# A change to a kernel

A Trainium2 kernel in Tile for eight cores. Each change is traced through the code before it is run; then its result is given, and at the end why.

## The inputs

From the reference program:

~~~python
D_MODEL = 1024
BATCH = 1
SEQ = 1024
DEPTH = 2
N_A_LAYERS = DEPTH // 2
N_B_LAYERS = DEPTH - N_A_LAYERS
RET_HEADS = 4
RET_QK_DIM = 256
RET_V_DIM = 512
RET_WIDTH = RET_HEADS * RET_V_DIM
RET_QK_WIDTH = RET_HEADS * RET_QK_DIM
RET_CHUNK = 128
ROPE_BASE = 10000.0
SB_HEADS = 8
SB_QK_DIM = 128
SB_V_DIM = 256
SB_QK_WIDTH = SB_HEADS * SB_QK_DIM
SB_WIDTH = SB_HEADS * SB_V_DIM
SB_BLOCK = 128
EPS = 1e-6
kernel_name = "yoco_retention_stickbreaking_hybrid"
_drawn_inputs = setup_float32
def setup_float32(seed: int = 0) -> dict:
    key = jax.random.key(0)
    ks = jax.random.split(key, 12)
    d = D_MODEL
    ret_in_cols = 2 * RET_QK_WIDTH + 2 * RET_WIDTH
    sb_in_cols = SB_QK_WIDTH + SB_WIDTH
    kv_cols = SB_QK_WIDTH + SB_WIDTH
    def gain(k, shape):
        return 1.0 + 0.02 * jax.random.normal(k, shape, jnp.float32)
    def dense(k, shape, fan_in):
        return jax.random.normal(k, shape, jnp.float32) * (fan_in ** -0.5)
    return {
        "x": jax.random.normal(ks[0], (BATCH, SEQ, d), jnp.float32),
        "ret_norm_pre": gain(ks[1], (N_A_LAYERS, d)),
        "ret_w_in": dense(ks[2], (N_A_LAYERS, d, ret_in_cols), d),
        "ret_w_out": dense(ks[3], (N_A_LAYERS, RET_WIDTH, d), RET_WIDTH),
        "ret_norm_post": gain(ks[4], (N_A_LAYERS, d)),
        "kv_norm": gain(ks[5], (d,)),
        "w_kv": dense(ks[6], (d, kv_cols), d),
        "sb_norm_pre": gain(ks[7], (N_B_LAYERS, d)),
        "sb_w_in": dense(ks[8], (N_B_LAYERS, d, sb_in_cols), d),
        "sb_w_out": dense(ks[9], (N_B_LAYERS, SB_WIDTH, d), SB_WIDTH),
        "sb_norm_post": gain(ks[10], (N_B_LAYERS, d)),
    }
def setup_float32(seed=0):
    import zlib
    import numpy as np
    out = dict(_drawn_inputs(seed))
    spreads = {}
    factors = {'ret_norm_post': 3.309, 'kv_norm': 4.223, 'sb_norm_pre': 4.375, 'sb_norm_post': 5.052}
    for name, (base, spread) in spreads.items():
        noise = np.random.default_rng([zlib.crc32(name.encode()), seed]).standard_normal(out[name].shape)
        drawn = base * np.exp(spread * noise) if base else spread * noise
        out[name] = __import__('jax').numpy.asarray(drawn.astype(out[name].dtype))
    for name, factor in factors.items():
        out[name] = (out[name] * factor).astype(out[name].dtype)
    return out
def setup_inputs():
    return {k: jnp.asarray(v).astype(jnp.bfloat16) for k, v in setup_float32(0).items()}
~~~

## The kernel

This version passes the check below. Lines that stand in the diff are not repeated here, as marked.

~~~python
import math
import numpy as np
import concourse.bass as bass
from concourse import mybir
from concourse.libnrt import (
    TRN2_NUM_CORES_PER_NODE,
    PhysicalAddress,
    get_dma_mask_from_physical,
    logical_to_physical_core_id,
)
from concourse.kernels.custom_comms.operand import DstId, remote_transfer
AF = mybir.ActivationFunctionType
ALU = mybir.AluOpType
BF = mybir.dt.bfloat16
F32 = mybir.dt.float32
F16 = mybir.dt.float16
ET = mybir.EngineType
GROUPS = [list(range(8))]
EPS = 1e-6
def _h(a):
    return np.ascontiguousarray(a).astype(np.float16)
def input_shard_spec():
    return {}
def p2p(arm, sem, moves):
    c = arm.logical % 8
    me = arm.pa.phys
    todo = []
    for n, (d, src, dst) in enumerate(moves(c)):
        to = logical_to_physical_core_id(arm.logical - c + d, arm.node_id_4, trn_type="TRN2")
        todo.append((bin(get_dma_mask_from_physical(me, to)).count("1"), n, to, src, dst))
    each = 16 // len(todo)
    if sum(t[0] < 16 for t in todo) * each > 8:
        each //= 2
    taken, out = 0, []
    for _, _, to, src, dst in sorted(todo, key=lambda t: t[:2]):
        free = get_dma_mask_from_physical(me, to) & ~taken
        mask = sum(1 << e for e in [e for e in range(16) if free >> e & 1][:each])
        taken |= mask
        pa = PhysicalAddress.from_phys(to)
        out.append(remote_transfer(dst_ids=[DstId(rid=pa.rid, pnc=pa.pnc)], dma_engine_mask=mask, remote_sem=sem, src=src, dst=dst))
    return out
def kernel(tc, ins, outs):
    nc = tc.nc
    x_d = ins["x"][0]
    w_in = ins["ret_w_in"][0].rearrange("(k p) n -> p k n", p=128)
    w_out = ins["ret_w_out"][0].rearrange("(k p) n -> p k n", p=128)
    w_kv = ins["w_kv"].rearrange("(k p) n -> p k n", p=128)
    s_in = ins["sb_w_in"][0].rearrange("(k p) n -> p k n", p=128)
    inv = (1.0 / (10000.0 ** (np.arange(128, dtype=np.float32) / 128.0))).astype(np.float32)
    eye = np.eye(128, dtype=np.float32)
    jj, ii = np.meshgrid(np.arange(128), np.arange(128), indexing="ij")
# ... lines 52 to 58 stand in the diff
        pos = (128 * (2 * np.arange(4)[:, None] + par) + np.arange(128)[None, :]).reshape(-1)
        ang = inv[:, None] * pos[None, :].astype(np.float32)
        tab[c, :, 0] = 0.25 * np.cos(ang)
        tab[c, :, 1] = 0.25 * np.sin(ang)
        lg = np.log1p(-(2.0 ** (-5.0 - hd)))
        for n, shift in enumerate((0, 128 * (2 * par - 1))):
            dd = (256 * np.arange(4)[:, None] + shift + np.arange(128)[None, :]).reshape(1, -1) - np.arange(128)[:, None]
            tab[c, :, 2 + n] = np.where(dd >= 0, np.exp(lg * np.maximum(dd, 0)), 0.0)
    tab_d = nc.inline_tensor(_h(tab), name="c_tab")
    pid = nc.sync.partition_id()
    par = (pid >> 1) & 1
    hd = ((pid >> 2) & 1) * 2 + (pid & 1)
    with (
        tc.sbuf_pool(name="cst", bufs=1) as cp,
        tc.sbuf_pool(name="big", bufs=12) as bigp,
        tc.sbuf_pool(name="wk", bufs=1) as wp,
        tc.sbuf_pool(name="rot", bufs=2) as rp,
        tc.sbuf_pool(name="sm", bufs=4) as sp,
        tc.psum_pool(name="mm", bufs=5) as mmp,
        tc.psum_pool(name="tp", bufs=3) as tpp,
        tc.manual_schedule(engines={ET.PE, ET.DVE, ET.Activation, ET.Pool, ET.SP}),
    ):
        def mm_tile():
# ... lines 82 to 90 stand in the diff
        xT = bigp.tile([128, 8, 512], F16, name="xT", tag="big")
        for b in range(4):
            nc.sync.dma_start(out=x_sb[:, b, :], in_=x_d[bass.ds(par * 128 + 256 * b, 128), :])
        nc.sync.dma_start(out=gr[1][:], in_=ins["kv_norm"].rearrange("(a p) -> a p", p=128))
        nc.sync.dma_start(out=gr[2][:], in_=ins["sb_norm_pre"][0].rearrange("(a p) -> a p", p=128))
        wqk = bigp.tile([128, 2, 8, 256], BF, name="wqk", tag="big")
        nc.sync.dma_start(out=wqk[:, 1], in_=w_in[:, :, bass.ds(hd * 256 + 1024, 256)])
        tab = wp.tile([128, 4, 512], F16, name="tab")
        nc.sync.dma_start(out=tab[:], in_=tab_d[bass.ds(pid, 1)][0])
        wv = bigp.tile([128, 8, 512], BF, name="wv", tag="big")
        nc.sync.dma_start(out=wv[:], in_=w_in[:, :, bass.ds(hd * 512 + 2048, 512)])
# ... lines 102 to 113 stand in the diff
        nc.vector.memset(mhalf[:], -0.5)
        zeros = cp.tile([128, 1], F32, name="zeros")
# ... lines 116 to 125 stand in the diff
        for _ in range(5):
            nc.tensor.matmul(wps[:], lhsT=wrm[:, 0:128], rhs=wrm[:], start=True, stop=True)
        identb = cp.tile([128, 128], BF, name="identb")
        nc.vector.tensor_copy(identb[:], ident)
        id32 = cp.tile([8, 8], F32, name="id32")
        nc.vector.tensor_copy(id32[:], cst[0:8, 0:8])
        gT = cp.tile([128, 24], F32, name="gT")
        def gain(n):
            grh = cp.tile([8, 128], F32, name=f"grh{n}")
            nc.vector.tensor_copy(grh[:], gr[n][:])
            gps = mm_tile()
            nc.tensor.matmul(gps[:, 0:8], lhsT=grh[:], rhs=id32[:], start=True, stop=True)
            nc.vector.tensor_copy(gT[:, 8 * n:8 * n + 8], gps[:, 0:8])
        ssq = cp.tile([128, 4], F32, name="ssq")
        rx = cp.tile([128, 4], F32, name="rx")
        gain(0)
        def x_square(b, eng):
            if eng == "act":
                junk = rp.tile([128, 1024], F16, name="junk")
                nc.scalar.activation(junk[:], x_sb[:, b, :], AF.Square, accum_out=ssq[:, b:b + 1])
            else:
                t2 = rp.tile([128, 1024], F16, name="junkd", tag="t2")
                nc.vector.tensor_tensor_reduce(out=t2[:], in0=x_sb[:, b, :], in1=x_sb[:, b, :], scale=1.0, scalar=0.0, op0=ALU.mult, op1=ALU.add, accum_out=ssq[:, b:b + 1])
        for b in range(4):
            s = slice(b * 128, (b + 1) * 128)
            tp = tp_tile(BF)
            for k in range(8):
                nc.tensor.transpose(tp[:, k, :], x_sb[:, b, k * 128:(k + 1) * 128], identb[:])
            nc.vector.tensor_tensor(xT[:, 0:5, s], tp[:, 0:5], gT[:, 0:5].unsqueeze(2).to_broadcast([128, 5, 128]), op=ALU.mult)
            for k in range(5, 8):
                nc.scalar.activation(xT[:, k, s], tp[:, k, :], AF.Copy, scale=gT[:, k:k + 1])
        for b in range(4):
            x_square(b, ("act", "dve")[b % 2])
        def proj(n):
            out = []
            for m in range(2):
                ps = mm_tile()
                for k in range(8):
                    nc.tensor.matmul(ps[:], lhsT=wqk[:, n, k, m * 128:(m + 1) * 128], rhs=xT[:, k, :], start=(k == 0), stop=(k == 7))
                out.append(ps)
            return out
        def rope(dst, ps):
            parts = []
            for m in range(2):
                for f in range(2):
                    a = rp.tile([128, 512], F16, name=f"r{m}{f}")
                    nc.vector.tensor_tensor(a[:], ps[m][:], csr[:, f, :], op=ALU.mult)
                    parts.append(a)
            nc.vector.tensor_tensor(dst[:, 0, :], parts[0][:], parts[3][:], op=ALU.subtract)
            nc.vector.tensor_tensor(dst[:, 1, :], parts[1][:], parts[2][:], op=ALU.add)
        for _ in range(2):
            nc.tensor.matmul(wps[:], lhsT=wrm[:, 0:128], rhs=wrm[:], start=True, stop=True)
        kps = proj(1)
        kT = [wp.tile([128, 2, 512], F16, name=f"kT{n}", tag=f"kT{n}") for n in range(2)]
        vS = [wp.tile([128, 4, 512], F16, name=f"vS{n}", tag=f"vS{n}") for n in range(2)]
        qT = wp.tile([128, 2, 512], F16, name="qT", tag="qT")
        def v_proj(b):
            ps = mm_tile()
            for k in range(8):
                nc.tensor.matmul(ps[:], lhsT=xT[:, k, b * 128:(b + 1) * 128], rhs=wv[:, k, :], start=(k == 0), stop=(k == 7))
            nc.scalar.activation(vS[0][:, b, :], ps[:], AF.Copy, scale=rx[:, b:b + 1])
        rsqrt(rx[:], ssq[:], 4, 1.0 / 1024)
        diag = wp.tile([128, 4, 128], F32, name="diag", tag="ysA")
        nc.vector.tensor_tensor(diag[:], ident.unsqueeze(1).to_broadcast([128, 4, 128]), rx[:].unsqueeze(2).to_broadcast([128, 4, 128]), op=ALU.mult)
        v_proj(0)
        rps = mm_tile()
        nc.tensor.matmul(rps[:], lhsT=ones[:], rhs=diag[:].rearrange("p a b -> p (a b)"), start=True, stop=True)
        csr = wp.tile([128, 2, 512], F32, name="csr", tag="csr")
        for m in range(2):
            nc.vector.tensor_tensor(csr[:, m, :], rps[:], tab[:, m, :], op=ALU.mult)
        rope(kT[0], kps)
        for b in range(1, 4):
            v_proj(b)
        gain(1)
        gain(2)
        with tc.collective(replica_groups=GROUPS, shared_outs=[kT[1][:], vS[1][:]], sems=3) as cc:
            passed = cc.remote_sem_update_broadcast(cc.sems[2]).ins
            for n, t in enumerate((kT, vS)):
                for arm in tc.SwitchCoreId([ET.Pool], n=TRN2_NUM_CORES_PER_NODE):
                    cc.remote_dma_fused(p2p(arm, cc.sems[n].sem, lambda c: [(c ^ 2, t[0][:], t[1][:])]))
            for n, t in enumerate((kT, vS)):
                cc.wait_inc(cc.sems[n], 16, acquire=[t[1][:]])
            cc.wait_inc(cc.sems[2], passed.remote_sem_inc(), acquire=[kT[1][:]])
        wkv = bigp.tile([128, 8, 512], BF, name="wkv", tag="big")
        nc.gpsimd.memset(wkv[0:1, 0, 0:1], 0.0)
        nc.sync.dma_start(out=wkv[:, :, 0:128], in_=s_in[:, :, bass.ds(pid * 128, 128)])
        nc.sync.dma_start(out=wkv[:, :, 128:256], in_=w_kv[:, :, bass.ds(pid * 128, 128)])
# ... lines 213 to 230 stand in the diff
            for k in range(8):
                nc.tensor.matmul(ps[:], lhsT=xT[:, k, b * 128:(b + 1) * 128], rhs=wg[:, k, :], start=(k == 0), stop=(k == 7))
                if hook and k == 4:
                    hook()
            nc.scalar.activation(sg[:, b, :], ps[:], AF.Silu, scale=rx[:, b:b + 1])
        rope(qT, proj(0))
        wkv_h = wkv[:].bitcast(F16)
        wg2_h = wg2[:].bitcast(F16)
        gate_a(0)
        for k in range(8):
            nc.scalar.activation(wkv_h[:, k, 0:128], wkv[:, k, 0:128], AF.Copy, scale=gT[:, 16 + k:17 + k])
        ST = [[wp.tile([128, (4 - j) * 128], F16, name=f"ST{n}{j}") for j in range(4)] for n in range(2)]
        for j in range(4):
            for n in range(2):
                ps = mm_tile()
                W = (4 - j) * 128
                for m in range(2):
                    nc.tensor.matmul(ps[:, 0:W], lhsT=kT[n][:, m, j * 128:(j + 1) * 128], rhs=qT[:, m, j * 128:512], start=(m == 0), stop=(m == 1))
                nc.vector.tensor_tensor(ST[n][j][:], ps[:, 0:W], tab[:, 2 + n, 0:W], op=ALU.mult)
        ogs, ogTs, gn, mvs, rstd = {}, {}, {}, {}, {}
        def retain(b):
            ps = mm_tile()
            for j in range(b + 1):
                for n in range(2):
                    nc.tensor.matmul(ps[:], lhsT=ST[n][j][:, (b - j) * 128:(b - j + 1) * 128], rhs=vS[n][:, j, :], start=(j + n == 0), stop=(j == b and n == 1))
            gn[b] = ps
        def gn_stats(b):
            st = sp.tile([128, 6], F32, name="st")
            mvs[b] = sp.tile([128, 2], F32, name="mv")
            nc.vector.bn_stats(st[:], gn[b][:])
            nc.vector.bn_aggr(mvs[b][:], st[:])
        def gn_gate(b):
            mv = mvs[b]
            ogs[b] = rp.tile([128, 512], F16, name="og", tag="r01")
            nc.vector.scalar_tensor_tensor(ogs[b][:], gn[b][:], mv[:, 0:1], sg[:, b, :], op0=ALU.subtract, op1=ALU.mult)
            rstd[b] = sp.tile([128, 1], F32, name="rstd")
            rsqrt(rstd[b][:], mv[:, 1:2], 1, 1.0)
        ysn = [wp.tile([128, 2, 1024], F16, name=f"ysn{a}", tag=("ysA", "ysB")[a]) for a in range(2)]
        def og_transpose(b):
            tp = tp_tile()
            for k in range(4):
                nc.tensor.transpose(tp[:, k, :], ogs[b][:, k * 128:(k + 1) * 128], ident)
            ogTs[b] = rp.tile([128, 4, 128], F16, name="ogT", tag="r10")
            nc.scalar.copy(ogTs[b][:], tp[:, 0:4, :])
        def out_a(b, c):
            ps = mm_tile()
            for k in range(4):
                nc.tensor.matmul(ps[:], lhsT=ogTs[b][:, k, :], rhs=wo[:, k, c * 512:(c + 1) * 512], start=(k == 0), stop=(k == 3))
            o = ysn[b // 2][:, b % 2, c * 512:(c + 1) * 512]
            if c or b > 1:
# ... lines 281 to 348 stand in the diff
            return inc
        def wait_u(cc, sems, a, inc):
            for g in range(2):
                cc.wait_inc(sems[g], inc, acquire=[uA[a][:, 4 * g:4 * g + 4]])
        retain(0)
        gn_stats(0)
        gn_gate(0)
        retain(1)
        gn_stats(1)
        gate_a(1, lambda: og_transpose(0))
        gn_gate(1)
        out_a(0, 0)
        og_transpose(1)
# ... lines 362 to 376 stand in the diff
        for k in range(8):
            nc.vector.tensor_scalar(wg2_h[:, k, :], wg2[:, k, :], gT[:, 16 + k:17 + k], None, op0=ALU.mult)
# ... lines 379 to 411 stand in the diff
        v2 = wp.tile([128, 8, 256], F16, name="v2", tag="vS0")
        def proj_b(a, parts):
            s = slice(a * 512, (a + 1) * 512)
            ps = {n: mm_tile() for n in parts}
            for k in range(8):
                for n in parts:
                    w = wkv_h[:, k, n * 128:(n + 1) * 128] if n < 2 else wg2_h[:, k, (n - 2) * 128:(n - 1) * 128]
                    nc.tensor.matmul(ps[n][:], lhsT=w, rhs=uA[a][:, k, :], start=(k == 0), stop=(k == 7))
            return ps
        def qk_b(a, ps):
            s = slice(a * 512, (a + 1) * 512)
            nc.scalar.copy(q2[:, s], ps[0][:])
            nc.scalar.copy(k2[:, s], ps[1][:])
        def gate_b(a, ps):
            s = slice(a * 512, (a + 1) * 512)
            for e in range(2):
                sig = rp.tile([128, 512], F16, name="sig", tag="r10")
                nc.scalar.activation(sig[:], ps[2 + e][:], AF.Sigmoid)
                nc.vector.tensor_tensor(sgT[:, e, s], ps[2 + e][:], sig[:], op=ALU.mult)
        def v2_proj(t):
            ps = mm_tile()
            for u in range(2):
                for k in range(8):
                    nc.tensor.matmul(ps[:, u * 256:(u + 1) * 256], lhsT=uA[t // 4][:, k, (t + u) % 4 * 128:((t + u) % 4 + 1) * 128], rhs=wkv_h[:, k, 256:512], start=(k == 0), stop=(k == 7))
            nc.scalar.copy(v2[:, t:t + 2, :], ps[:].rearrange("p (u f) -> p u f", u=2))
        scl = -1.0 / math.sqrt(128.0)
        nP, wS, oS, ysrc, wTs = {}, {}, {}, {}, {}
        ybr = [bigp.tile([128, 4, 1024], F16, name=f"ybr{a}", tag="big") for a in range(2)]
        def sb_scores(i):
            W = (i + 1) * 128
            if i in (7, 6, 5, 4, 3):
                nP[i] = bigp.tile([128, 2, 1024], F32, name="nP", tag="big")[:]
            elif i == 2:
                low = bigp.tile([128, 2, 1024], F32, name="nP", tag="big")
                nP[2], nP[1], nP[0] = low[:, :, 0:384], low[:, :, 384:640], low[:, :, 640:768]
            for lo in reversed(range(0, W, 512)):
                hi = min(lo + 512, W)
                ps = mm_tile()
                nc.tensor.matmul(ps[:, 0:hi - lo], lhsT=q2[:, i * 128:(i + 1) * 128], rhs=k2[:, lo:hi], start=True, stop=(hi != W))
                if hi == W:
                    nc.tensor.matmul(ps[:, hi - lo - 128:hi - lo], lhsT=ident, rhs=smask, start=False, stop=True)
                nc.scalar.activation(nP[i][:, 0, lo:hi], ps[:, 0:hi - lo], AF.Sigmoid, scale=scl)
        def sb_weights(i, cut=0):
            W = (i + 1) * 128
            n, P = nP[i][:, 0], nP[i][:, 1]
            rev = slice(W - 1, None, -1)
            nc.vector.tensor_tensor_scan(P[:, rev], data0=n[:, rev], data1=zeros[:].to_broadcast([128, W]), initial=1.0, op0=ALU.mult, op1=ALU.add)
            if i < 4:
                w = wp.tile([128, W], F16, name=f"w{i}", tag=f"ST0{3 - i}")
            else:
                w = rp.tile([128, 1024], F16, name="w", tag="w")
            wS[i] = w
            nc.vector.memset(w[:, W - 1:W], 0.0)
            nc.vector.tensor_tensor(w[:, cut:W - 1], P[:, cut + 1:W], P[:, cut:W - 1], op=ALU.subtract)
            if cut:
                nc.gpsimd.tensor_tensor(w[:, 0:cut], P[:, 1:cut + 1], P[:, 0:cut], op=ALU.subtract)
        def sb_transpose(i):
            w = wS[i]
            tp = tp_tile()
            for j in range(i, -1, -1):
                nc.tensor.transpose(tp[:, j, :], w[:, j * 128:(j + 1) * 128], ident)
            wTs[i] = rp.tile([128, 8, 128], F16, name="wT", tag="wT")
            nc.scalar.copy(wTs[i][:, 0:i + 1, :], tp[:, 0:i + 1, :])
        def sb_out(i):
            ps = mm_tile()
            for e in range(2):
                for j in range(i + 1):
                    nc.tensor.matmul(ps[:, e * 128:(e + 1) * 128], lhsT=v2[:, j, e * 128:(e + 1) * 128], rhs=wTs[i][:, j, :], start=(j == 0), stop=(j == i))
            oS[i] = rp.tile([128, 2, 128], F16, name="ogt")
            nc.vector.tensor_tensor(oS[i][:], ps[:, 0:256].rearrange("p (e t) -> p e t", e=2), sgT[:, :, i * 128:(i + 1) * 128], op=ALU.mult)
        def sb_y(i):
            if i in (3, 1, 7, 5):
                ysrc[i // 2] = wp.tile([128, 2, 1024], F16, name="ysrc", tag=("ysA", "ysB")[i // 2 % 2])
            ys = ysrc[i // 2]
            for c in range(2):
                ps = mm_tile()
                for e in range(2):
# ... lines 489 to 557 stand in the diff
            sb_weights(1)
            sb_transpose(2)
            sb_weights(0)
            qk = proj_b(1, (0, 1))
            sb_out(3)
            sb_out(2)
            qk_b(1, qk)
            sb_transpose(1)
            sb_transpose(0)
            sb_y(3)
            inc = send_block(3)
            sb_scores(7)
            sb_out(1)
            sb_y(2)
            send_block(2)
            sb_out(0)
            sb_y(1)
            send_block(1)
            ps = proj_b(1, (2, 3))
            sb_weights(7)
            h_rows(1)
            sb_y(0)
            send_block(0)
            send_residual(cc, cc.sems[11])
            sb_scores(6)
            gate_b(1, ps)
            sb_weights(6)
            v2_proj(4)
# ... lines 586 to 592 stand in the diff
            sb_weights(5)
            sb_transpose(6)
            sb_out(7)
            sb_weights(4)
            sb_out(6)
            sb_y(7)
            send_block(7)
            sb_transpose(5)
            sb_y(6)
            send_block(6)
            sb_out(5)
            sb_transpose(4)
            sb_y(5)
            send_block(5)
            sb_out(4)
            ps = sum_rows((7, 6))
# ... lines 609 to 612 stand in the diff
~~~

## The check

Each version is built for the chip and then run in the instruction-level simulator with its race detector on. The run must end, and the outputs must be finite and agree with the reference within bounds. A version can fail by a data race, a semaphore race, a deadlock, NaN or inf, wrong values, a read of memory that it has not written, or a refusal by the build. The simulator fills memory that was never written with NaN and refuses most reads of bytes that still belong to an earlier tile. Tile gives a tile its slot at its first write; tiles of one tag take their slots in the order in which the code first writes them, while other ready work may be reordered; a deadlock over slots is found when the kernel is built. The race detector takes semaphore waits and drains, with what follows from them, as order. Queue order serves between TensorE's matmuls and transposes, except in the row-tile case below; on another engine it does not order a compute instruction's write after an earlier compute instruction's read, whatever the distance. It also counts as data races, when nothing orders them, two engines on one PSUM bank and 32-partition quadrant, reads included; two matmuls from different row tiles of one tiling mode into one bank and quadrant; and two Pool instructions in which different Q7 cores both read or both write the same 16 partitions, the cores being counted from each operand's start partition. A wait on an engine's compute instruction covers its earlier compute instructions. Most reads of SBUF or PSUM bytes last written under another tensor's name are refused, padding included.

## Change 1, to the kernel above

~~~diff
--- before.py
+++ after.py
@@ -52,7 +52,9 @@
     sb_mask = np.where(ii >= jj, -60000.0, 0.0)
     pick = np.zeros((128, 240), np.float32)
     pick[np.arange(128), 112 + np.arange(128) % 16] = 1.0
-    cst_d = nc.inline_tensor(_h(np.concatenate([eye, sb_mask, pick], 1)), name="c_cst")
+    pick2 = np.zeros((128, 192), np.float32)
+    pick2[np.arange(128), 64 + np.arange(128) % 64] = 1.0
+    cst_d = nc.inline_tensor(_h(np.concatenate([eye, sb_mask, pick, pick2], 1)), name="c_cst")
     tab = np.zeros((8, 128, 4, 512), np.float32)
     for c in range(8):
         par, hd = c >> 1 & 1, 2 * (c >> 2) + (c & 1)
@@ -82,9 +84,9 @@
             return mmp.tile([128, 512], F32, name="mm")
         def tp_tile(dt=F16):
             return tpp.tile([128, 8, 128], dt, name="tp", tag="tp")
-        cst = cp.tile([128, 496], F16, name="cst")
+        cst = cp.tile([128, 688], F16, name="cst")
         nc.scalar.dma_start(out=cst[:], in_=cst_d[:, :])
-        ident, smask, pick = cst[:, 0:128], cst[:, 128:256], cst[:, 256:496]
+        ident, smask, pick, pick2 = cst[:, 0:128], cst[:, 128:256], cst[:, 256:496], cst[:, 496:688]
         gr = [cp.tile([8, 128], BF, name=f"gr{n}") for n in range(3)]
         nc.scalar.dma_start(out=gr[0][:], in_=ins["ret_norm_pre"][0].rearrange("(a p) -> a p", p=128))
         x_sb = bigp.tile([128, 4, 1024], BF, name="x_sb", tag="big")
@@ -102,12 +104,13 @@
         nc.sync.dma_start(out=wqk[:, 0], in_=w_in[:, :, bass.ds(hd * 256, 256)])
         wg = bigp.tile([128, 8, 512], BF, name="wg", tag="big")
         nc.sync.dma_start(out=wg[:], in_=w_in[:, :, bass.ds(hd * 512 + 4096, 512)])
-        x_own = wp.tile([128, 1024], BF, name="x_own")
+        x_own = wp.tile([128, 2, 512], BF, name="x_own")
         for a in range(2):
-            nc.sync.dma_start(out=x_own[64 * a:64 * a + 64, :], in_=x_d[bass.ds(pid * 64 + 512 * a, 64), :])
+            for cc in range(2):
+                nc.sync.dma_start(out=x_own[64 * cc:64 * cc + 64, a], in_=x_d[bass.ds(pid * 64 + 512 * a, 64), cc * 512:(cc + 1) * 512])
         wo = bigp.tile([128, 4, 1024], BF, name="wo", tag="big")
         nc.sync.dma_start(out=wo[:], in_=w_out[:, bass.ds(hd * 4, 4), :])
-        ress = [wp.tile([128, 4, 1024], BF, name=f"res{a}") for a in range(2)]
+        ress = [wp.tile([128, 8, 512], BF, name=f"res{a}") for a in range(2)]
         for a in range(2):
             nc.gpsimd.memset(ress[a][:], 0.0)
         mhalf = cp.tile([128, 8], F32, name="mhalf")
@@ -116,10 +119,17 @@
         nc.vector.memset(zeros[:], 0.0)
         ones = cp.tile([128, 128], F32, name="ones")
         nc.vector.memset(ones[:], 1.0)
-        def rsqrt(dst, ssq, n, scale, q=slice(0, 128)):
+        def rsqrt(dst, ssq, n, scale):
             tmp = sp.tile([128, 8], F32, name="rs_tmp")
-            nc.vector.tensor_scalar(tmp[q, 0:n], ssq, scale, EPS, op0=ALU.mult, op1=ALU.add)
-            nc.gpsimd.tensor_tensor(dst, tmp[q, 0:n], mhalf[q, 0:n], op=ALU.pow)
+            nc.vector.tensor_scalar(tmp[:, 0:n], ssq, scale, EPS, op0=ALU.mult, op1=ALU.add)
+            nc.gpsimd.tensor_tensor(dst, tmp[:, 0:n], mhalf[:, 0:n], op=ALU.pow)
+        g2 = cp.tile([128, 128], F32, name="g2")
+        for cc in range(2):
+            nc.gpsimd.tensor_copy(g2[:, 64 * cc:64 * cc + 64], pick2[:, 64:128])
+        def row_sums(st, n):
+            ps = mm_tile()
+            nc.tensor.matmul(ps[:, 0:n], lhsT=g2[:], rhs=st, start=True, stop=True)
+            return ps[:, 0:n]
         wrm = rp.tile([128, 512], BF, name="wrm", tag="r00")
         nc.vector.memset(wrm[:], 0.0)
         wps = mm_tile()
@@ -213,18 +223,22 @@
         nc.sync.dma_start(out=wkv[:, :, 256:512], in_=w_kv[:, :, bass.ds(pid * 256 + 1024, 256)])
         wg2 = wp.tile([128, 8, 256], BF, name="wg2")
         nc.sync.dma_start(out=wg2[:], in_=s_in[:, :, bass.ds(pid * 256 + 1024, 256)])
-        gpost = cp.tile([128, 1024], BF, name="gpost")
-        nc.sync.dma_start(out=gpost[:], in_=ins["ret_norm_post"][0:1, :].to_broadcast([128, 1024]))
+        gpost = cp.tile([128, 512], BF, name="gpost")
+        for cc in range(2):
+            nc.sync.dma_start(out=gpost[64 * cc:64 * cc + 64, :], in_=ins["ret_norm_post"][0:1, cc * 512:(cc + 1) * 512].to_broadcast([64, 512]))
         wo2 = wp.tile([128, 2, 1024], BF, name="wo2")
         nc.sync.dma_start(out=wo2[:], in_=ins["sb_w_out"][0][bass.ds(pid * 256, 256), :].rearrange("(k p) n -> p k n", p=128))
-        gpost2 = cp.tile([128, 1024], BF, name="gpost2")
-        nc.sync.dma_start(out=gpost2[:], in_=ins["sb_norm_post"][0:1, :].to_broadcast([128, 1024]))
-        own_ssq = cp.tile([128, 1], F32, name="own_ssq")
-        junk = rp.tile([128, 1024], F16, name="junk")
-        nc.scalar.activation(junk[:], x_own[:], AF.Square, accum_out=own_ssq[:])
-        own_r = cp.tile([128, 1], F32, name="own_r")
-        own_inv = cp.tile([128, 1], F32, name="own_inv")
-        xu = wp.tile([128, 1024], F16, name="xu")
+        gpost2 = cp.tile([128, 512], BF, name="gpost2")
+        for cc in range(2):
+            nc.sync.dma_start(out=gpost2[64 * cc:64 * cc + 64, :], in_=ins["sb_norm_post"][0:1, cc * 512:(cc + 1) * 512].to_broadcast([64, 512]))
+        own_sq = cp.tile([128, 2], F32, name="own_sq")
+        for a in range(2):
+            junk = rp.tile([128, 512], F16, name="junk5", tag="junk")
+            nc.scalar.activation(junk[:], x_own[:, a], AF.Square, accum_out=own_sq[:, a:a + 1])
+        own_ssq = cp.tile([128, 2], F32, name="own_ssq")
+        own_r = cp.tile([128, 2], F32, name="own_r")
+        own_inv = cp.tile([128, 2], F32, name="own_inv")
+        xu = wp.tile([128, 2, 512], F16, name="xu")
         sg = wp.tile([128, 4, 512], F16, name="sg", tag="sg")
         def gate_a(b, hook=None):
             ps = mm_tile()
@@ -281,68 +295,61 @@
                 nc.scalar.activation(o, ps[:], AF.Copy, scale=rstd[b][:])
             else:
                 nc.vector.tensor_scalar(o, ps[:], rstd[b][:], None, op0=ALU.mult)
-        yb = bigp.tile([128, 4, 1024], F16, name="yb", tag="big")
+        yb = bigp.tile([128, 2, 2, 1024], F16, name="yb", tag="big")
         uA = [bigp.tile([128, 8, 512], F16, name=f"uA{a}", tag="big") for a in range(2)]
-        yg = wp.tile([128, 1024], F16, name="yg", tag="yg")
-        h1 = wp.tile([128, 1024], F32, name="h1", tag="h1")
+        yg = wp.tile([128, 2, 512], F16, name="yg", tag="yg")
+        h1 = wp.tile([128, 2, 512], F32, name="h1", tag="h1")
         uTs = [wp.tile([128, 8, 64], F16, name=f"uT{a}") for a in range(2)]
-        st3 = cp.tile([128, 6], F32, name="st3")
-        sm = cp.tile([128, 3], F32, name="sm")
-        ry = cp.tile([128, 1], F32, name="ry")
-        hs = cp.tile([128, 2], F32, name="hs")
-        rh = cp.tile([128, 1], F32, name="rh")
-        dg = cp.tile([128, 2, 64], F16, name="dg")
         def send_rows(cc, sem, a):
             def moves(c):
                 h, pr = 2 * (c >> 2) + (c & 1), c >> 1 & 1
-                return [(4 * u + 2 * pr + s, ysn[a][64 * s:64 * s + 64, u], yb[64 * a:64 * a + 64, h]) for u in range(2) for s in range(2)]
+                at = 64 * (h & 1)
+                return [(4 * u + 2 * pr + s, ysn[a][64 * s:64 * s + 64, u], yb[at:at + 64, a, h >> 1]) for u in range(2) for s in range(2)]
             for arm in tc.SwitchCoreId([ET.Pool], n=TRN2_NUM_CORES_PER_NODE):
                 cc.remote_dma_fused(p2p(arm, sem.sem, moves))
-        ysm = {}
-        def h_sum(a, c):
-            q, s = slice(64 * a, 64 * a + 64), slice(c * 512, (c + 1) * 512)
-            t2 = rp.tile([128, 2, 512], F16, name="t2", tag="t2")
-            ysm[c] = y = rp.tile([128, 512], F16, name="ysm")
-            nc.vector.tensor_tensor(t2[q], yb[q, 0:2, s], yb[q, 2:4, s], op=ALU.add)
-            nc.vector.tensor_tensor(y[q], t2[q, 0], t2[q, 1], op=ALU.add)
-        def h_sums(a, c):
-            q, s = slice(64 * a, 64 * a + 64), slice(c * 512, (c + 1) * 512)
-            y = ysm[c]
-            junk = rp.tile([128, 1024], F16, name="junk")
-            nc.scalar.activation(junk[q, 0:512], y[q], AF.Square, accum_out=st3[q, c:c + 1])
-            nc.vector.tensor_tensor(yg[q, s], y[q], gpost[q, s], op=ALU.mult)
-            nc.scalar.activation(junk[q, 512:1024], yg[q, s], AF.Square, accum_out=st3[q, 4 + c:5 + c])
+        st3s, rys = {}, {}
+        def h_sum(a):
+            ps = mm_tile()
+            for cc in range(2):
+                for u in range(2):
+                    nc.tensor.matmul(ps[:], lhsT=pick2[:, 64 - 64 * cc:192 - 64 * cc], rhs=yb[:, a, u, cc * 512:(cc + 1) * 512], start=(cc + u == 0), stop=(cc + u == 2))
+            st3s[a] = st3 = cp.tile([128, 3], F32, name=f"st3{a}")
+            nc.vector.tensor_tensor(yg[:, a], ps[:], gpost[:], op=ALU.mult)
+            junk = rp.tile([128, 512], F16, name="junk5", tag="junk")
+            nc.scalar.activation(junk[:], ps[:], AF.Square, accum_out=st3[:, 0:1])
             j2 = rp.tile([128, 512], F16, name="j2", tag="r11")
-            nc.vector.tensor_tensor_reduce(out=j2[q], in0=yg[q, s], in1=x_own[q, s], scale=1.0, scalar=0.0, op0=ALU.mult, op1=ALU.add, accum_out=st3[q, 2 + c:3 + c])
-        def h_norm(a, hook1=None, hook2=None):
-            q = slice(64 * a, 64 * a + 64)
-            nc.vector.tensor_tensor(sm[q, 0:1], st3[q, 0:1], st3[q, 1:2], op=ALU.add)
-            rsqrt(ry[q], sm[q, 0:1], 1, 1.0 / 1024, q)
-            nc.vector.tensor_scalar(sm[q, 1:2], st3[q, 2:3], st3[q, 3:4], 2.0, op0=ALU.add, op1=ALU.mult)
-            nc.vector.tensor_tensor(sm[q, 2:3], st3[q, 4:5], st3[q, 5:6], op=ALU.add)
-            if hook1:
-                hook1()
-            nc.vector.tensor_scalar(hs[q, 0:1], sm[q, 2:3], ry[q], sm[q, 1:2], op0=ALU.mult, op1=ALU.add)
-            nc.vector.tensor_scalar(hs[q, 1:2], hs[q, 0:1], ry[q], own_ssq[q], op0=ALU.mult, op1=ALU.add)
-            rsqrt(rh[q], hs[q, 1:2], 1, 1.0 / 1024, q)
-            if hook2:
-                hook2()
-            nc.vector.tensor_scalar(dg[q, 0, :], cst[q, q], rh[q], own_inv[q], op0=ALU.mult, op1=ALU.mult)
-            nc.vector.tensor_scalar(dg[q, 1, :], cst[q, q], rh[q], ry[q], op0=ALU.mult, op1=ALU.mult)
-        def h_transpose(a):
-            q = slice(64 * a, 64 * a + 64)
+            nc.vector.tensor_tensor_reduce(out=j2[:], in0=yg[:, a], in1=x_own[:, a], scale=2.0, scalar=0.0, op0=ALU.mult, op1=ALU.add, accum_out=st3[:, 1:2])
+            junk = rp.tile([128, 512], F16, name="junk5", tag="junk")
+            nc.scalar.activation(junk[:], yg[:, a], AF.Square, accum_out=st3[:, 2:3])
+        def h_norm(a, hook=None):
+            ps = row_sums(st3s[a][:], 3)
+            rys[a] = ry = cp.tile([128, 1], F32, name=f"ry{a}")
+            rsqrt(ry[:], ps[:, 0:1], 1, 1.0 / 1024)
+            sm = sp.tile([128, 2], F32, name="sm")
+            nc.vector.tensor_copy(sm[:], ps[:, 1:3])
+            if hook:
+                hook()
+            hs = sp.tile([128, 2], F32, name="hs")
+            nc.vector.tensor_scalar(hs[:, 0:1], sm[:, 1:2], ry[:], sm[:, 0:1], op0=ALU.mult, op1=ALU.add)
+            nc.vector.tensor_scalar(hs[:, 1:2], hs[:, 0:1], ry[:], own_ssq[:, a:a + 1], op0=ALU.mult, op1=ALU.add)
+            rh = sp.tile([128, 1], F32, name="rh")
+            rsqrt(rh[:], hs[:, 1:2], 1, 1.0 / 1024)
+            return rh
+        def h_transpose(a, rh):
+            dg = rp.tile([128, 2, 64], F16, name="dg")
+            nc.vector.tensor_scalar(dg[:, 0, :], pick2[:, 64:128], rh[:], own_inv[:, a:a + 1], op0=ALU.mult, op1=ALU.mult)
+            nc.vector.tensor_scalar(dg[:, 1, :], pick2[:, 64:128], rh[:], rys[a][:], op0=ALU.mult, op1=ALU.mult)
             ps = mm_tile()
             for k in range(8):
-                b = slice(k * 128, (k + 1) * 128)
+                q, b = slice(64 * (k // 4), 64 * (k // 4) + 64), slice(k % 4 * 128, k % 4 * 128 + 128)
                 o = ps[:, k * 64:(k + 1) * 64]
-                nc.tensor.matmul(o, lhsT=xu[q, b], rhs=dg[q, 0, :], start=True, stop=False)
-                nc.tensor.matmul(o, lhsT=yg[q, b], rhs=dg[q, 1, :], start=False, stop=True)
+                nc.tensor.matmul(o, lhsT=xu[q, a, b], rhs=dg[q, 0, :], start=True, stop=False)
+                nc.tensor.matmul(o, lhsT=yg[q, a, b], rhs=dg[q, 1, :], start=False, stop=True)
             for g in range(2):
                 ev = nc.scalar.copy if g else nc.vector.tensor_copy
                 ev(uTs[a][:, 4 * g:4 * g + 4, :], ps[:, 256 * g:256 * g + 256].rearrange("p (k t) -> p k t", k=4))
         def h_rows(a):
-            q = slice(64 * a, 64 * a + 64)
-            nc.vector.scalar_tensor_tensor(h1[q], yg[q], ry[q], x_own[q], op0=ALU.mult, op1=ALU.add)
+            nc.vector.scalar_tensor_tensor(h1[:, a], yg[:, a], rys[a][:], x_own[:, a], op0=ALU.mult, op1=ALU.add)
         def send_u(cc, sems, a):
             for g in range(2):
                 inc = cc.remote_dma_broadcast_einops(uA[a][:, 4 * g:4 * g + 4].rearrange("p k (r t) -> p k r t", r=8), uTs[a][:, 4 * g:4 * g + 4], remote_sem=sems[g], repeat="R P k t -> S P k R t")
@@ -362,15 +369,16 @@
         out_a(0, 1)
         out_a(1, 0)
         out_a(1, 1)
-        rsqrt(own_r[:], own_ssq[:], 1, 1.0 / 1024)
+        nc.vector.tensor_copy(own_ssq[:], row_sums(own_sq[:], 2))
+        rsqrt(own_r[:], own_ssq[:], 2, 1.0 / 1024)
         nc.vector.tensor_scalar(own_inv[:], own_ssq[:], 1.0 / 1024, EPS, op0=ALU.mult, op1=ALU.add)
         nc.vector.tensor_tensor(own_inv[:], own_inv[:], own_r[:], op=ALU.mult)
-        nc.vector.tensor_scalar(xu[:], x_own[:], own_r[:], None, op0=ALU.mult)
-        with tc.collective(replica_groups=GROUPS, shared_outs=[yb[0:64]], sems=2) as cc:
+        nc.vector.tensor_tensor(xu[:], x_own[:], own_r[:].unsqueeze(2).to_broadcast([128, 2, 512]), op=ALU.mult)
+        with tc.collective(replica_groups=GROUPS, shared_outs=[yb[:, 0]], sems=2) as cc:
             passed = cc.remote_sem_update_broadcast(cc.sems[1]).ins
             send_rows(cc, cc.sems[0], 0)
-            cc.wait_inc(cc.sems[0], 16, acquire=[yb[0:64]])
-            cc.wait_inc(cc.sems[1], passed.remote_sem_inc(), acquire=[yb[0:64]])
+            cc.wait_inc(cc.sems[0], 16, acquire=[yb[:, 0]])
+            cc.wait_inc(cc.sems[1], passed.remote_sem_inc(), acquire=[yb[:, 0]])
         def fold_kv(ks):
             for k in ks:
                 nc.scalar.activation(wkv_h[:, k, 128:512], wkv[:, k, 128:512], AF.Copy, scale=gT[:, 8 + k:9 + k])
@@ -379,33 +387,32 @@
         fold_kv(range(4))
         gate_a(2)
         retain(2)
-        gate_a(3)
-        h_sum(0, 0)
-        h_sums(0, 0)
         gn_stats(2)
         gn_gate(2)
+        gate_a(3)
+        h_sum(0)
         og_transpose(2)
         retain(3)
-        h_sum(0, 1)
-        h_sums(0, 1)
+        gn_stats(3)
+        gn_gate(3)
         out_a(2, 0)
-        h_norm(0, lambda: gn_stats(3), lambda: gn_gate(3))
+        rh = h_norm(0)
         out_a(2, 1)
-        fold_kv(range(4, 8))
         og_transpose(3)
-        h_transpose(0)
+        h_transpose(0, rh)
         out_a(3, 0)
         out_a(3, 1)
+        fold_kv(range(4, 8))
         h_rows(0)
         warm = sp.tile([128, 1], F32, name="warm")
         nc.scalar.activation(warm[:], zeros[:], AF.Sigmoid)
-        with tc.collective(replica_groups=GROUPS, shared_outs=[uA[0][:, 0:4], uA[0][:, 4:8], yb[64:128]], sems=4) as cc:
+        with tc.collective(replica_groups=GROUPS, shared_outs=[uA[0][:, 0:4], uA[0][:, 4:8], yb[:, 1]], sems=4) as cc:
             passed = cc.remote_sem_update_broadcast(cc.sems[3]).ins
             inc = send_u(cc, cc.sems[0:2], 0)
             send_rows(cc, cc.sems[2], 1)
             wait_u(cc, cc.sems[0:2], 0, inc)
-            cc.wait_inc(cc.sems[2], 16, acquire=[yb[64:128]])
-            cc.wait_inc(cc.sems[3], passed.remote_sem_inc(), acquire=[yb[64:128]])
+            cc.wait_inc(cc.sems[2], 16, acquire=[yb[:, 1]])
+            cc.wait_inc(cc.sems[3], passed.remote_sem_inc(), acquire=[yb[:, 1]])
         q2 = wp.tile([128, 1024], F16, name="q2", tag="kT0")
         k2 = wp.tile([128, 1024], F16, name="k2", tag="kT1")
         sgT = wp.tile([128, 2, 1024], F16, name="sgT", tag="sg")
@@ -489,69 +496,69 @@
                     nc.tensor.matmul(ps[:], lhsT=oS[i][:, e, :], rhs=wo2[:, e, c * 512:(c + 1) * 512], start=(e == 0), stop=(e == 1))
                 ev = nc.scalar.copy if c or i < 6 else nc.vector.tensor_copy
                 ev(ys[:, i % 2, c * 512:(c + 1) * 512], ps[:])
-        hf = wp.tile([128, 1024], BF, name="hf", tag="yg")
-        outv = outs[0][0].rearrange("(i q) d -> q i d", q=128)
-        y2 = wp.tile([128, 1024], F32, name="y2", tag="csr")
-        sq = cp.tile([128, 2], F32, name="sq")
-        r2 = cp.tile([128, 1], F32, name="r2")
+        hfs = wp.tile([128, 2, 512], BF, name="hfs", tag="yg")
+        outv = outs[0][0].rearrange("(a i c p) (h f) -> a h i p c f", a=2, i=4, p=16, h=2)
         def send_block(i):
             return cc.remote_dma_broadcast_einops(ybr[i // 4][:, i % 4], ysrc[i // 2][:, i % 2], remote_sem=cc.sems[i], rearrange="R (S p) f -> S (R p) f", sizes=dict(S=8, p=16))
-        def gather(sem, blocks):
+        def gather(sem, hf, res):
             for arm in tc.SwitchCoreId([ET.Pool], n=TRN2_NUM_CORES_PER_NODE):
                 if arm.logical % 8:
                     me = DstId(rid=arm.pa.rid, pnc=arm.pa.pnc)
                     for _ in range(6):
                         cc.remote_dma_fused([remote_transfer(dst_ids=[me], dma_engine_mask=0xFFFF, remote_sem=sem)])
-                cc.remote_dma_fused(p2p(arm, sem, lambda c: [(0, hf[16 * i:16 * i + 16, :], ress[i // 4][16 * c:16 * c + 16, i % 4]) for i in blocks]))
+                cc.remote_dma_fused(p2p(arm, sem, lambda c: [(0, hf[n], res[n][:, c]) for n in range(2)]))
         def sum_rows(blocks):
             for i in blocks:
                 cc.wait_inc(cc.sems[i], inc, acquire=[ybr[i // 4][:, i % 4]])
-            ps = [mm_tile() for _ in range(2)]
-            for n, i in enumerate(blocks):
-                for c in range(2):
-                    nc.tensor.matmul(ps[c][:], lhsT=pick[:, 112 - 16 * i:240 - 16 * i], rhs=ybr[i // 4][:, i % 4, c * 512:(c + 1) * 512], start=(n == 0), stop=(n == len(blocks) - 1))
+            ps = mm_tile()
+            todo = [(i, c) for i in blocks for c in range(2)]
+            for n, (i, c) in enumerate(todo):
+                at = 64 * c + 16 * (i % 4)
+                nc.tensor.matmul(ps[:], lhsT=pick[:, 112 - at:240 - at], rhs=ybr[i // 4][:, i % 4, c * 512:(c + 1) * 512], start=(n == 0), stop=(n == len(todo) - 1))
             return ps
-        def finish_rows(blocks, sem, ps=None):
-            b0, nb = min(blocks), len(blocks)
-            q = slice(16 * b0, 16 * (b0 + nb))
-            ps = ps or sum_rows(blocks)
+        def finish_rows(blocks, sem, ps):
+            a, b0, nb = blocks[0] // 4, min(blocks) % 4, len(blocks)
+            sq = sp.tile([128, 1], F32, name="sq")
+            junk = rp.tile([128, 512], F16, name="junk5", tag="junk")
+            nc.scalar.activation(junk[:], ps[:], AF.Square, accum_out=sq[:])
+            y2 = wp.tile([128, 512], F32, name="y2", tag="csr")
+            nc.vector.tensor_tensor(y2[:], ps[:], gpost2[:], op=ALU.mult)
+            r2 = sp.tile([128, 1], F32, name="r2")
+            rsqrt(r2[:], row_sums(sq[:], 1), 1, 1.0 / 1024)
+            hf = hfs[:, sem % 2]
+            nc.vector.scalar_tensor_tensor(hf, y2[:], r2[:], h1s[:, a], op0=ALU.mult, op1=ALU.add)
+            rows = [slice(64 * c + 16 * b0, 64 * c + 16 * (b0 + nb)) for c in range(2)]
+            res = [ress[a][q] for q in rows]
+            gather(cc.sems[sem].sem, [hfs[q, sem % 2] for q in rows], res)
+            cc.wait_inc(cc.sems[sem], 96, acquire=res)
             for c in range(2):
-                s = slice(c * 512, (c + 1) * 512)
-                junk = rp.tile([128, 1024], F16, name="junk")
-                nc.scalar.activation(junk[q, 0:512], ps[c][q, :], AF.Square, accum_out=sq[q, c:c + 1])
-                nc.vector.tensor_tensor(y2[q, s], ps[c][q, :], gpost2[q, s], op=ALU.mult)
-            nc.vector.tensor_tensor(sq[q, 0:1], sq[q, 0:1], sq[q, 1:2], op=ALU.add)
-            rsqrt(r2[q, :], sq[q, 0:1], 1, 1.0 / 1024, q)
-            nc.vector.scalar_tensor_tensor(hf[q, :], y2[q, :], r2[q, :], h1s[q, :], op0=ALU.mult, op1=ALU.add)
-            res = ress[b0 // 4][:, b0 % 4:b0 % 4 + nb]
-            gather(cc.sems[sem].sem, sorted(blocks))
-            cc.wait_inc(cc.sems[sem], 96, acquire=[res])
-            nc.sync.dma_start(out=outv[:, b0:b0 + nb], in_=res)
+                eng = (nc.sync, nc.scalar)[c]
+                for i in range(nb):
+                    at = 64 * c + 16 * (b0 + i)
+                    eng.dma_start(out=outv[a, c, b0 + i], in_=ress[a][at:at + 16])
         qk_b(0, proj_b(0, (0, 1)))
-        ps = proj_b(0, (2, 3))
-        for c in range(2):
-            h_sum(1, c)
-            h_sums(1, c)
-        h_norm(1)
+        h_sum(1)
         v2_proj(0)
-        h_transpose(1)
         for i in (3, 2, 1, 0):
             sb_scores(i)
+        rh = h_norm(1)
         v2_proj(2)
-        h1s = wp.tile([128, 1024], F32, name="h1s", tag="vS1")
+        h_transpose(1, rh)
+        ps = proj_b(0, (2, 3))
+        sb_weights(3)
+        h1s = wp.tile([128, 2, 512], F32, name="h1s", tag="vS1")
         with tc.collective(replica_groups=GROUPS, shared_outs=[uA[1][:, 0:4], uA[1][:, 4:8]], sems=2) as cc:
             wait_u(cc, cc.sems[0:2], 1, send_u(cc, cc.sems[0:2], 1))
         def send_residual(cc, sem):
             for a in range(2):
                 def moves(c):
-                    i = 4 * a + c // 2
-                    return [(4 * (c % 2) + n, h1[64 * a + 16 * n:64 * a + 16 * n + 16, :], h1s[16 * i:16 * i + 16, :]) for n in range(4)]
+                    i = 16 * (c // 2)
+                    return [(4 * (c % 2) + n, h1[at + 16 * n:at + 16 * n + 16, a], h1s[at + i:at + i + 16, a]) for n in range(4) for at in (0, 64)]
                 for arm in tc.SwitchCoreId([ET.Pool], n=TRN2_NUM_CORES_PER_NODE):
                     cc.remote_dma_fused(p2p(arm, sem.sem, moves))
-        outs_l = [ybr[i // 4][:, i % 4] for i in range(8)] + [ress[0][:], ress[1][:, 2:4], ress[1][:, 0:2], h1s[:]]
+        outs_l = [ybr[i // 4][:, i % 4] for i in range(8)] + [ress[0][:], ress[1][:], h1s[:]]
         with tc.collective(replica_groups=GROUPS, shared_outs=outs_l, sems=13) as cc:
             passed = cc.remote_sem_update_broadcast(cc.sems[12]).ins
-            sb_weights(3)
             gate_b(0, ps)
             sb_weights(2)
             sb_transpose(3)
@@ -586,7 +593,7 @@
             sb_scores(5)
             cc.wait_inc(cc.sems[11], 24, acquire=[h1s[:]])
             cc.wait_inc(cc.sems[12], passed.remote_sem_inc(), acquire=[h1s[:]])
-            finish_rows((3, 2, 1, 0), 8)
+            finish_rows((3, 2, 1, 0), 8, sum_rows((3, 2, 1, 0)))
             v2_proj(6)
             sb_transpose(7)
             sb_scores(4)
@@ -609,4 +616,4 @@
             sb_y(4)
             send_block(4)
             finish_rows((7, 6), 9, ps)
-            finish_rows((5, 4), 10)
+            finish_rows((5, 4), 10, sum_rows((5, 4)))
~~~

### Trace

1. Hunks, in order.
 - Constants: `pick2` [128,192] is added and `cst` widens from 496 to 688 columns.
 - `x_own` becomes [128,2,512], with the column half on partition halves. `ress` becomes [128,8,512].
 - `rsqrt` loses `q`. `g2` and `row_sums` are new; the latter takes an `mm` PSUM slot.
 - `gpost` and `gpost2` become [128,512]. `own_sq`, `own_ssq`, `own_r` and `own_inv` have 2 columns.
 - `yb` becomes [128,2,2,1024], and `send_rows` gets new destinations.
 - `h_sum`, `h_norm`, `h_transpose` and `h_rows` are rewritten over 128 partitions.
 - `hfs`, `outv`, `gather`, `sum_rows`, `finish_rows` and `send_residual` are re-laid; `outs_l` has 11 entries and semaphores 8 to 12 stay.
 - Several calls move.

2. `pick2[p, 64 + p % 64] = 1`. Slice 64:192 (cc=0) puts the one at column p%64; slice 0:128 (cc=1) puts it at 64+p%64. `g2` takes `pick2[:, 64:128]` twice, so g2[p,m]=1 where p%64 == m%64. Pool copies F16 SBUF to F32 SBUF, which touches no PSUM. `row_sums` therefore adds the two halves of a token and leaves the sum on both.

3. Is `cc` spoiled by the new loops? At kernel level they run before or between `with ... as cc` bodies; in `h_sum` `cc` is local. `send_block` and `gather` read it inside the last `with`, which has rebound it. No clash.

4. `send_rows`: core c=0 has h=0, pr=0, and writes slot h>>1=0 at partitions 0-63 on cores 0, 1, 4, 5. Core 1 (h=1) writes partitions 64-127, slot 0. Core 5 (h=3) writes partitions 64-127, slot 1. Each destination gets four pieces that fill `yb[:, a]`. There are still four moves per core, so the increments behind `wait_inc(cc.sems[0], 16, ...)` are unchanged.

5. `h_sum`: the flag sums cc+u run 0, 1, 1, 2, so start falls on the first and stop on the last. All four matmuls have K=128. Rows 64cc+t receive token t, column half cc, matching `gpost` and `x_own[:, a]`. DVE and ACT both read `ps`, one bank. Tile serializes two engines on a bank within a tensor, so that is ordered.

6. `h_norm`: with columns s0=Σy², s1=2Σ(yg·x), s2=Σyg², `hs` = (s2·ry+s1)·ry+own_ssq, which is |x+ry·yg|². The values are right. `rsqrt` reads PSUM on DVE; Pool sees only SBUF.

7. `h_transpose`: `q, b = slice(64 * (k // 4), 64 * (k // 4) + 64), slice(k % 4 * 128, ...)`, with one `ps = mm_tile()`.
 - k=0: lhsT `xu[0:64, a, 0:128]`, rhs `dg[0:64, 0, :]`, output columns 0:64.
 - k=3: still partitions 0-63, output columns 192:256.
 - k=4: lhsT `xu[64:128, a, 0:128]`, rhs `dg[64:128, 0, :]`, output columns 256:320.
 - k=7: partitions 64-127, columns 448:512.
 Arithmetic: dg holds diagonals at p%64, so the values are the intended transpose.

8. Is the row tile constant within that bank? A K=64 operand starting at partition 0 uses row tile 0; one starting at 64 uses row tile 64. M=128 in every case, so both are tiles of one 64-row mode and write all four quadrants. `ps` is [128,512] F32, 2048 bytes, exactly one bank. The removed code took `q = slice(64 * a, 64 * a + 64)`, one row tile for all sixteen matmuls of a `ps`; the new code mixes two.

9. Does a wait stand between k=3's second matmul and k=4's first? All sixteen matmuls are consecutive on TensorE. Their inputs `xu`, `yg` and `dg` were complete for k=0 already, so k=4 needs no new wait. The only readers, the two `ev` copies, come after the loop. Tile gives two TensorE instructions queue order only. The Trainium skill's PSUM page says that different row tiles may not access one bank at the same time and that software must synchronize them; it measured a collision error or wrong sums. Disjoint columns do not help, as the conflict is per bank and quadrant. The race check names this pair. Nothing closes it, so it is a PSUM data race, first met in `h_transpose(0, rh)`.

10. Could the build stop earlier on PSUM slots? `retain(2)` is now drained by `gn_gate(2)` before `gate_a(3)`. `h_sum` holds one slot and `row_sums` one. `proj_b(0, (2, 3))` holds two from after `h_transpose(1, rh)` until `gate_b(0, ps)`. Five slots suffice. In SBUF, `gpost` and `gpost2` shrink by 2048 bytes together, against 384 for `cst` and 512 for `g2`; the remaining growth is small.

11. `gather` counts: two moves give each=8, or 4 when both paths are narrow, so 16 or 8 per sender. The former moves, one per block, gave 4 or 2 each for four blocks and 8 or 4 each for two, the same totals, so 96 stands. `send_residual` has eight moves: each is 2 or 1, twice per destination, against 4 or 2 once. 24 stands.

12. `sum_rows`: `at` peaks at 64+48=112, and `pick[:, 0:128]` is in range. Rows of absent blocks come out zero, and EPS keeps `r2` finite. `outv[a, c, b0 + i]` is [16,8,512], equal to `ress[a][at:at + 16]`. The residual rows land at 64·half+16·(c//2), the same partition as `at`.

13. Weighing: layouts, counts and slots hold. The one fault is two row tiles writing one bank and quadrant without a wait, present on every schedule because the matmuls are adjacent. The forecast is a reported data race in the transposes of `h_transpose(0, rh)`.

Verdict before the run: it fails with a data race (chance of passing: 5 in 100).

### Result

The version failed with a data race.

~~~text
concourse.bass_interp.WorkerRaceCondition: Worker process crashed during simulation: 1 (exit code 1), 2 (exit code 1), 3 (exit code 1), 4 (exit code 1), 5 (exit code 1), 6 (exit code 1), 7 (exit code 1), 8 (exit code 1)
Worker 1 raised bass_rust.PsumBankConflict: PSUM bank conflict (core 0): PE WRITE(mm_1066) and the earlier PE WRITE(mm_1066) both use PSUM bank 0, partitions 0-31, and nothing orders them: the earlier instruction is PE instruction #452 and engine PE is only synchronized with PE instructions through #420. PSUM collision: two Tensor Engine matmuls from different row tiles (stationary operands at SBUF partitions 0 and 64, tiling mode 64x128) write the same PSUM bank quadrant (partitions 0-127 and 0-127) without ordering. The PE array runs different row tiles of one tiling mode concurrently; on tr [cut]
Prior Instruction I-1074 :  PE Matmult out=[dt.float32@mm_1066_set+192:[[512, 128], [1, 64]]] in=[dt.float16@dg_1063_set+64:[[128, 64], [1, 64]], dt.float16@yg_718_set+384:[[1024, 64], [1, 128]]] start_tensor_calc=False stop_tensor_calc=True tile_size=(64, 128) tile_position=(0, 0) ldweights=False  layer=timed_kernel
Current Instruction I-1075 :  PE Matmult out=[dt.float32@mm_1066_set+256:[[512, 128], [1, 64]]] in=[dt.float16@dg_1063_set+8192:[[128, 64], [1, 64]], dt.float16@xu_625_set+65536:[[1024, 64], [1, 128]]] start_tensor_calc=True stop_tensor_calc=False tile_size=(64, 128) tile_position=(64, 0) ldweights=False  layer=timed_kernel
Prior Instruction Traceback:
File "kernel.py", line 402, in kernel
h_transpose(0, rh)
File "kernel.py", line 347, in h_transpose
nc.tensor.matmul(o, lhsT=yg[q, a, b], rhs=dg[q, 1, :], start=False, stop=True)
~~~

## Trying a fix

Steps 8 and 9 found it: `mm_1066` is the single `ps` of `h_transpose(0, rh)`. I-1074 is k=3's `yg` matmul at row tile 0 (+192), I-1075 k=4's `xu` matmul at row tile 64 (+256). Each row tile needs its own bank.

~~~diff
--- before.py
+++ after.py
@@ -340,13 +340,13 @@
             nc.vector.tensor_scalar(dg[:, 0, :], pick2[:, 64:128], rh[:], own_inv[:, a:a + 1], op0=ALU.mult, op1=ALU.mult)
             nc.vector.tensor_scalar(dg[:, 1, :], pick2[:, 64:128], rh[:], rys[a][:], op0=ALU.mult, op1=ALU.mult)
-            ps = mm_tile()
+            ps = [mm_tile() for _ in range(2)]
             for k in range(8):
                 q, b = slice(64 * (k // 4), 64 * (k // 4) + 64), slice(k % 4 * 128, k % 4 * 128 + 128)
-                o = ps[:, k * 64:(k + 1) * 64]
+                o = ps[k // 4][:, k % 4 * 64:(k % 4 + 1) * 64]
                 nc.tensor.matmul(o, lhsT=xu[q, a, b], rhs=dg[q, 0, :], start=True, stop=False)
                 nc.tensor.matmul(o, lhsT=yg[q, a, b], rhs=dg[q, 1, :], start=False, stop=True)
             for g in range(2):
                 ev = nc.scalar.copy if g else nc.vector.tensor_copy
-                ev(uTs[a][:, 4 * g:4 * g + 4, :], ps[:, 256 * g:256 * g + 256].rearrange("p (k t) -> p k t", k=4))
+                ev(uTs[a][:, 4 * g:4 * g + 4, :], ps[g][:, 0:256].rearrange("p (k t) -> p k t", k=4))
         def h_rows(a):
             nc.vector.scalar_tensor_tensor(h1[:, a], yg[:, a], rys[a][:], x_own[:, a], op0=ALU.mult, op1=ALU.add)
~~~

Row tile 0 now writes only `ps[0]` and row tile 64 only `ps[1]`, two live tiles in separate banks, in both calls. Each is read by one engine. The `mm` pool has five slots and both tiles are freed by their copies, so no slot deadlock is expected. The remaining risk is a fault the race hid: the reuse of `hfs[:, 0]` by semaphore 10 after 8, or `acquire` on partition slices of `ress[1]`. Chance of passing: 77 in 100.

The patched version passed the check.

The passing run confirms that two `mm` tiles, one per row tile, remove the race in both calls of `h_transpose`, and that the two faults the forecast feared, over `hfs[:, 0]` and slices of `ress[1]`, were not reported; the patched version was not run on a chip. The patch cures the fault without a wait between the two row tiles, keeps the re-layout, and gives up one more of five `mm` slots during the transposes.

## Why change 1 failed

The deciding rule, in the check's text and on the Trainium skill's PSUM page, is that different row tiles of one tiling mode may not write one bank and quadrant unordered; queue order does not serve there.

The removed code used `q = slice(64 * a, 64 * a + 64)`, one row tile per `ps`; the change makes `q` depend on `k // 4`, so one `ps` takes row tile 0 and then row tile 64. The hazard is real on trn2: the skill page measured error 1004 at four or more fp32 columns per matmul (these write 64), and silently wrong sums at one or two.

The trace in hindsight. Steps 7 to 9 decided it.

The sizes of step 10 hold on a recount: `gpost` and `gpost2` lose 1024 bytes each, `cst` gains 384 and `g2` takes 512. Its slot order holds too, since `ps = proj_b(0, (2, 3))` does follow `h_transpose(1, rh)`, and five slots still suffice with two tiles in `h_transpose`.

The counts of step 11 (96 and 24) and the layouts of steps 4, 5, 6 and 12 were left open by the failure; the patched version keeps those lines and passes with them in the simulator.

To carry over. When a matmul loop's operand slices are changed to start at different partitions with K=64, check that all matmuls into one PSUM bank and quadrant keep one row tile, or that a wait or an explicit drain stands between different row tiles, since TensorE queue order does not separate row tiles and disjoint columns do not help.
